# Reversed block and pair order in attention A and the output stages, smaller double-buffered weight staging, and a new split of the gate jobs between filler and tail

A Trainium2 kernel in Tile, reviewed for correctness before it was run.

## The reference

~~~python
import math
import jax, jax.numpy as jnp
from jax import lax
import numpy as np
D_MODEL = 1024
BATCH = 1
SEQ = 2048
DEPTH = 1
CHUNK = 64
Q_BLOCK = 128
ROPE_THETA = 500000.0
ROPE_FRACTION = 4
LN_EPS = 1e-5
A_HEADS = 8
A_HEAD_DIM = 64
A_WIDTH = A_HEADS * A_HEAD_DIM
IDX_HEADS = 8
IDX_DIM = 32
TOPK_MAX = 256
B_HEADS = 4
B_HEAD_DIM = 64
B_WIDTH = B_HEADS * 2 * B_HEAD_DIM
MEM_LEN = 256
C_HEADS = 4
C_HEAD_DIM = 128
C_WIDTH = C_HEADS * C_HEAD_DIM
N_BRANCH = 3
DEEPNORM_ALPHA = (2.0 * DEPTH) ** 0.25
DEEPNORM_BETA = (8.0 * DEPTH) ** -0.25
IN_SPLITS = (
    A_HEADS * A_HEAD_DIM,
    A_HEAD_DIM,
    A_HEAD_DIM,
    A_WIDTH,
    IDX_HEADS * IDX_DIM,
    IDX_DIM,
    IDX_HEADS,
    B_WIDTH,
    B_WIDTH,
    B_WIDTH,
    B_WIDTH,
    C_WIDTH,
    C_WIDTH,
    N_BRANCH * D_MODEL,
)
VALUE_SPLITS = (2, 9)
IN_WIDTH = sum(IN_SPLITS)
kernel_name = 'hybrid_dsa_diffattn_memxattn_deepnorm'
def _split_cols(h, sizes):
    offs = np.cumsum(sizes)[:-1].tolist()
    return jnp.split(h, offs, axis=-1)
def _layer_norm(x, g, b):
    xf = x.astype(jnp.float32)
    mu = jnp.mean(xf, -1, keepdims=True)
    var = jnp.mean(jnp.square(xf - mu), -1, keepdims=True)
    y = (xf - mu) * lax.rsqrt(var + LN_EPS) * g.astype(jnp.float32) + b.astype(jnp.float32)
    return y.astype(x.dtype)
def _partial_rope(x, pos):
    d = x.shape[-1]
    r = d // ROPE_FRACTION
    half = r // 2
    inv = jnp.power(ROPE_THETA, -jnp.arange(half, dtype=jnp.float32) * (2.0 / r))
    ang = pos[:, None] * inv[None, :]
    cos = jnp.cos(ang)[:, None, :]
    sin = jnp.sin(ang)[:, None, :]
    xf = x.astype(jnp.float32)
    x1, x2, xp = xf[..., :half], xf[..., half:r], xf[..., r:]
    out = jnp.concatenate([x1 * cos - x2 * sin, x2 * cos + x1 * sin, xp], axis=-1)
    return out.astype(x.dtype)
def _chunk_limit(t):
    return (t // CHUNK + 1) * CHUNK
def _to_blocks(a, nb):
    a = a.reshape((a.shape[0], nb, Q_BLOCK) + a.shape[2:])
    return jnp.moveaxis(a, 1, 0)
def _from_blocks(a):
    a = jnp.moveaxis(a, 0, 1)
    return a.reshape((a.shape[0], a.shape[1] * a.shape[2]) + a.shape[3:])
def _dsa_attention(q, k, v, iq, ik, iw):
    seq = q.shape[1]
    nb = seq // Q_BLOCK
    n_sel = min(TOPK_MAX, seq // 4)
    key_pos = jnp.arange(seq)
    scale = A_HEAD_DIM ** -0.5
    def block(args):
        j, qb, iqb, iwb = args
        limit = _chunk_limit(j * Q_BLOCK + jnp.arange(Q_BLOCK))
        rel = jax.nn.relu(jnp.einsum('bqhd,bsd->bqhs', iqb, ik).astype(jnp.float32))
        score = jnp.einsum('bqh,bqhs->bqs', iwb.astype(jnp.float32), rel)
        score = jnp.where(key_pos[None, None, :] < limit[None, :, None], score, -jnp.inf)
        _, idx = lax.top_k(score, n_sel)
        ok = idx < limit[None, :, None]
        k_sel = jax.vmap(lambda kk, ii: kk[ii])(k, idx)
        v_sel = jax.vmap(lambda vv, ii: vv[ii])(v, idx)
        logits = jnp.einsum('bqhd,bqkd->bqhk', qb, k_sel).astype(jnp.float32) * scale
        logits = jnp.where(ok[:, :, None, :], logits, -jnp.inf)
        p = jax.nn.softmax(logits, axis=-1).astype(v.dtype)
        return jnp.einsum('bqhk,bqkd->bqhd', p, v_sel)
    out = lax.map(block, (jnp.arange(nb), _to_blocks(q, nb), _to_blocks(iq, nb), _to_blocks(iw, nb)))
    return _from_blocks(out)
def _diff_attention(q, k, v, lam):
    seq = q.shape[1]
    nb = seq // Q_BLOCK
    key_pos = jnp.arange(seq)
    scale = B_HEAD_DIM ** -0.5
    def block(args):
        j, qb = args
        limit = _chunk_limit(j * Q_BLOCK + jnp.arange(Q_BLOCK))
        logits = jnp.einsum('bqhcd,bshcd->bhcqs', qb, k).astype(jnp.float32) * scale
        logits = jnp.where(key_pos[None, :] < limit[:, None], logits, -jnp.inf)
        p = jax.nn.softmax(logits, axis=-1)
        a = (p[:, :, 0] - lam * p[:, :, 1]).astype(v.dtype)
        return jnp.einsum('bhqs,bshe->bqhe', a, v)
    out = lax.map(block, (jnp.arange(nb), _to_blocks(q, nb)))
    return _from_blocks(out)
def _memory_attention(q, mk, mv):
    logits = jnp.einsum('bqhd,bmhd->bhqm', q, mk).astype(jnp.float32) * (C_HEAD_DIM ** -0.5)
    p = jax.nn.softmax(logits, axis=-1).astype(mv.dtype)
    return jnp.einsum('bhqm,bmhd->bqhd', p, mv)
def setup_inputs(seed: int = 0) -> dict:
    key = jax.random.key(seed)
    ks = jax.random.split(key, 16)
    f32 = jnp.float32
    x = jax.random.normal(ks[0], (BATCH, SEQ, D_MODEL), f32)
    mem = jax.random.normal(ks[1], (BATCH, MEM_LEN, D_MODEL), f32)
    ln_in_g = 1.0 + 0.02 * jax.random.normal(ks[2], (D_MODEL,), f32)
    ln_in_b = 0.02 * jax.random.normal(ks[3], (D_MODEL,), f32)
    col_scale = jnp.concatenate([jnp.full((s,), DEEPNORM_BETA if i in VALUE_SPLITS else 1.0, f32)
                                 for i, s in enumerate(IN_SPLITS)])
    w_in = jax.random.normal(ks[4], (DEPTH, D_MODEL, IN_WIDTH), f32) * (D_MODEL ** -0.5) * col_scale
    kv_scale = jnp.concatenate([jnp.ones((C_WIDTH,), f32), jnp.full((C_WIDTH,), DEEPNORM_BETA, f32)])
    w_mem_kv = jax.random.normal(ks[5], (DEPTH, D_MODEL, 2 * C_WIDTH), f32) * (D_MODEL ** -0.5) * kv_scale
    diff_lambda = 0.1 * jax.random.normal(ks[6], (DEPTH, 4, B_HEAD_DIM), f32)
    diff_norm_g = 1.0 + 0.02 * jax.random.normal(ks[7], (DEPTH, 2 * B_HEAD_DIM), f32)
    w_proj_a = jax.random.normal(ks[8], (DEPTH, A_WIDTH, D_MODEL), f32) * (A_WIDTH ** -0.5) * DEEPNORM_BETA
    w_proj_b = jax.random.normal(ks[9], (DEPTH, B_WIDTH, D_MODEL), f32) * (B_WIDTH ** -0.5) * DEEPNORM_BETA
    w_proj_c = jax.random.normal(ks[10], (DEPTH, C_WIDTH, D_MODEL), f32) * (C_WIDTH ** -0.5) * DEEPNORM_BETA
    w_out = jax.random.normal(ks[11], (DEPTH, D_MODEL, D_MODEL), f32) * (D_MODEL ** -0.5) * DEEPNORM_BETA
    ln_g = 1.0 + 0.02 * jax.random.normal(ks[12], (DEPTH, D_MODEL), f32)
    ln_b = 0.02 * jax.random.normal(ks[13], (DEPTH, D_MODEL), f32)
    return {'x': x, 'mem': mem, 'ln_in_g': ln_in_g, 'ln_in_b': ln_in_b, 'w_in': w_in,
            'w_mem_kv': w_mem_kv, 'diff_lambda': diff_lambda, 'diff_norm_g': diff_norm_g,
            'w_proj_a': w_proj_a, 'w_proj_b': w_proj_b, 'w_proj_c': w_proj_c, 'w_out': w_out,
            'ln_g': ln_g, 'ln_b': ln_b}
def reference(x, mem, ln_in_g, ln_in_b, w_in, w_mem_kv, diff_lambda, diff_norm_g,
              w_proj_a, w_proj_b, w_proj_c, w_out, ln_g, ln_b):
    bsz, seq, _ = x.shape
    pos = jnp.arange(seq, dtype=jnp.float32)
    h = _layer_norm(x, ln_in_g, ln_in_b)
    for l in range(DEPTH):
        lam_init = 0.8 - 0.6 * math.exp(-0.3 * l)
        proj = h @ w_in[l]
        (a_q, a_k, a_v, a_gate, i_q, i_k, i_w, b_q, b_k, b_v, b_gate,
         c_q, c_gate, m_gate) = _split_cols(proj, IN_SPLITS)
        a_q = _partial_rope(a_q.reshape(bsz, seq, A_HEADS, A_HEAD_DIM), pos)
        a_k = _partial_rope(a_k[:, :, None, :], pos)[:, :, 0]
        i_q = _partial_rope(i_q.reshape(bsz, seq, IDX_HEADS, IDX_DIM), pos)
        i_k = _partial_rope(i_k[:, :, None, :], pos)[:, :, 0]
        i_w = i_w * ((IDX_HEADS * IDX_DIM) ** -0.5)
        o_a = _dsa_attention(a_q, a_k, a_v, i_q, i_k, i_w).reshape(bsz, seq, A_WIDTH)
        y_a = (o_a * jax.nn.silu(a_gate)) @ w_proj_a[l]
        b_q = _partial_rope(b_q.reshape(bsz, seq, 2 * B_HEADS, B_HEAD_DIM), pos)
        b_k = _partial_rope(b_k.reshape(bsz, seq, 2 * B_HEADS, B_HEAD_DIM), pos)
        b_q = b_q.reshape(bsz, seq, B_HEADS, 2, B_HEAD_DIM)
        b_k = b_k.reshape(bsz, seq, B_HEADS, 2, B_HEAD_DIM)
        b_v = b_v.reshape(bsz, seq, B_HEADS, 2 * B_HEAD_DIM)
        dl = diff_lambda[l].astype(jnp.float32)
        lam = jnp.exp(jnp.sum(dl[0] * dl[1])) - jnp.exp(jnp.sum(dl[2] * dl[3])) + lam_init
        o_b = _diff_attention(b_q, b_k, b_v, lam).astype(jnp.float32)
        o_b = (o_b * lax.rsqrt(jnp.mean(o_b * o_b, -1, keepdims=True) + LN_EPS)
               * diff_norm_g[l].astype(jnp.float32) * (1.0 - lam_init)).astype(h.dtype)
        y_b = (o_b.reshape(bsz, seq, B_WIDTH) * jax.nn.silu(b_gate)) @ w_proj_b[l]
        mk, mv = jnp.split(mem @ w_mem_kv[l], 2, axis=-1)
        mk = mk.reshape(bsz, MEM_LEN, C_HEADS, C_HEAD_DIM)
        mv = mv.reshape(bsz, MEM_LEN, C_HEADS, C_HEAD_DIM)
        o_c = _memory_attention(c_q.reshape(bsz, seq, C_HEADS, C_HEAD_DIM), mk, mv)
        y_c = (o_c.reshape(bsz, seq, C_WIDTH) * jax.nn.silu(c_gate)) @ w_proj_c[l]
        g = jax.nn.sigmoid(m_gate.reshape(bsz, seq, N_BRANCH, D_MODEL))
        merged = g[:, :, 0] * y_a + g[:, :, 1] * y_b + g[:, :, 2] * y_c
        h = _layer_norm(DEEPNORM_ALPHA * h + merged @ w_out[l], ln_g[l], ln_b[l])
    return h
_drawn_inputs = setup_inputs
def setup_inputs(seed=0):
    import zlib
    import numpy as np
    out = dict(_drawn_inputs(seed))
    spreads = {}
    factors = {'mem': 8.0,
     'ln_in_g': 2.759,
     'w_mem_kv': 8.0,
     'diff_lambda': 15.645,
     'diff_norm_g': 64.0,
     'w_proj_a': 8.0,
     'w_proj_c': 8.0,
     'ln_g': 8.346,
     'ln_b': 7.941}
    for name, (base, spread) in spreads.items():
        noise = np.random.default_rng([zlib.crc32(name.encode()), seed]).standard_normal(out[name].shape)
        drawn = base * np.exp(spread * noise) if base else spread * noise
        out[name] = __import__('jax').numpy.asarray(drawn.astype(out[name].dtype))
    for name, factor in factors.items():
        out[name] = (out[name] * factor).astype(out[name].dtype)
    return out
~~~

## The kernel before

This version passed the check below.

Parts that the change does not touch are left out, as marked.

~~~python
import math
from contextlib import ExitStack
import concourse.bass as bass
import concourse.tile as tile
from concourse import mybir
from concourse._compat import with_exitstack
from concourse.masks import make_identity
F32 = mybir.dt.float32
F32R = mybir.dt.float32r
BF16 = mybir.dt.bfloat16
F16 = mybir.dt.float16
I32 = mybir.dt.int32
AF = mybir.ActivationFunctionType
ALU = mybir.AluOpType
AX = mybir.AxisListType
PSUM = bass.MemoryType.PSUM
DRAM = bass.MemoryType.DRAM
S = 2048
D = 1024
NB = S // 128
NP = NB // 2
NQ = NB // 4
KT = D // 128
TOPK = 256
EPS = 1e-5
ALPHA = 2.0 ** 0.25
LAM_INIT = 0.8 - 0.6 * math.exp(0.0)
NEG = -1e30
LOW = -3e38
LAM_MAX = 1e24
PB = 6
EC = 1024
GV = 3
AHEAD = 1
EARLY = 4
WO = (1, 1)
YT = 8
YO = 1
APR = 2
GB = (4, 10)
FILL = (3.2, 0.08)
SQ_SCALE = 2.0 ** -80
SQ_LIM = 3.4028234663852886e38 * SQ_SCALE
C_AQ, C_AK, C_AV, C_AG = 0, 512, 576, 640
C_IQ, C_IK, C_IW = 1152, 1408, 1440
C_BQ, C_BK, C_BV, C_BG = 1448, 1960, 2472, 2984
C_CQ, C_CG, C_MG = 3496, 4008, 4520
IN_W = 7592
W_AI = 424
@with_exitstack
def tile_layer(ctx, tc, x, mem, ln_in_g, ln_in_b, w_in, w_mem_kv, diff_lambda, diff_norm_g,
               w_proj_a, w_proj_b, w_proj_c, w_out, ln_g, ln_b, rope, out):
    nc = tc.nc
    V, A, G, PE, SP = nc.vector, nc.scalar, nc.gpsimd, nc.tensor, nc.sync
    def rows(ap1d, n):
        return bass.AP(tensor=ap1d.tensor, offset=ap1d.offset, ap=[[0, 128], [1, n]])
    def split(H, L, src, eh, el):
        if eh is G:
            G.tensor_scalar(H, src, 1.0, 1.0, op0=ALU.mult, op1=ALU.mult)
        elif eh is A:
            A.copy(H, src)
        else:
            V.tensor_copy(H, src)
        el.tensor_tensor(L, src, H.bitcast(F32), op=ALU.subtract)
    def mm3(ps, lH, lL, rH, rL, start, stop):
        PE.matmul(ps, lH, rH, start=start, stop=False)
        PE.matmul(ps, lH, rL, start=False, stop=False)
        PE.matmul(ps, lL, rH, start=False, stop=stop)
    dr = ctx.enter_context(tc.tile_pool(name="dr", bufs=1, space=DRAM))
    def dram(name, shape, dt=F32):
        return dr.tile(shape, dt, name=name)
    ht_d = [dram(f"ht_d{p}", [128, 2, KT, 256]) for p in range(4)]
    h_d = [dram(f"h_d{b}", [128, D]) for b in range(NB)]
    qa_d = [[dram(f"qa_d{j}_{p}", [2, 256, 256]) for p in range(NP)] for j in range(2)]
    qi_d = [[dram(f"qi_d{j}_{p}", [2, 128, 256]) for p in range(NP)] for j in range(2)]
    ka_d = dram("ka_d", [128, S])
    va_d = dram("va_d", [128, NB, 128])
    ki_d = dram("ki_d", [128, S])
    iw_d = dram("iw_d", [128, NB, 8])
    bias_d = [dram(f"bias_d{b}", [128, (b + 1) * 128], BF16) for b in range(NB)]
    qb_d = [[dram(f"qb_d{j}_{p}", [2, 256, 256]) for p in range(NP)] for j in range(2)]
    kb_d = [[dram(f"kb_d{j}_{q}", [2, 256, 512]) for q in range(NQ)] for j in range(2)]
    vb_d = [[dram(f"vb_d{j}_{p}", [2, 128, 2, 256]) for p in range(NP)] for j in range(2)]
    mk_d = dram("mk_d", [128, 4, 2, 256])
    mv_d = dram("mv_d", [128, 2, 4, 2, 128])
    cq_d = [dram(f"cq_d{q}", [128, 4, 2, 512]) for q in range(NQ)]
    sg_d = [[dram(f"sg_d{r}_{q}", [128, 4, 512]) for q in range(NQ)] for r in range(3)]
    tm_d = [[dram(f"tm_d{r}_{q}", [128, KT, 512]) for q in range(NQ)] for r in range(3)]
    oa_d = [dram(f"oa_d{b}", [128, 512]) for b in range(NB)]
    ob_d = [dram(f"ob_d{b}", [128, 512]) for b in range(NB)]
    mg_d = [dram(f"mg_d{p}", [128, KT, 256]) for p in range(NP)]
    const = ctx.enter_context(tc.tile_pool(name="const", bufs=1))
    idf = const.tile([128, 128], F32, name="idf")
    make_identity(nc, idf)
    idr = const.tile([128, 128], F32R, name="idr")
    V.tensor_copy(idr, idf)
    diag = const.tile([128, 128], F32, name="diag")
    V.memset(diag, 0.0)
    V.memset(diag[0:64, 64:128], NEG)
    mhalf = const.tile([128, 1], F32, name="mhalf")
# ... lines 101 to 104 left out
    def norm_stats(pool, src, n=2):
        st = pool.tile([128, 4, 6], F32, name="st")[:, :n]
        for i in range(n):
            V.bn_stats(st[:, i], src[:, D // n * i:D // n * (i + 1)])
        mv = pool.tile([128, 2], F32, name="mv")
        V.bn_aggr(mv, st)
        rs = pool.tile([128, 1], F32, name="rs")
        rstd_of(pool, rs, mv[:, 1:2], 1.0)
        return mv[:, 0:1], rs
    def rope_apply(pool, view, nh, half, c0, p):
        w = 2 * half
        r = rp[:, 2 * p:2 * p + 2]
        ct = r[:, :, None, c0:c0 + w].to_broadcast([128, 2, nh, w])
        sn = r[:, :, None, c0 + w:c0 + w + half].to_broadcast([128, 2, nh, half])
        sp = r[:, :, None, c0 + w + half:c0 + 2 * w].to_broadcast([128, 2, nh, half])
        t = pool.tile([128, 2, nh, w], F32, name="rt", tag="rt", bufs=2)
        last_rope[0] = G.tensor_tensor(t[:, :, :, :half], view[:, :, :, half:w], sn, op=ALU.mult).ins
        G.tensor_tensor(t[:, :, :, half:w], view[:, :, :, :half], sp, op=ALU.mult)
        G.tensor_tensor(view[:, :, :, :w], view[:, :, :, :w], ct, op=ALU.mult)
        G.tensor_tensor(view[:, :, :, :w], view[:, :, :, :w], t, op=ALU.add)
    def w_view(w, r0, nk, c0, n):
        return bass.AP(tensor=w.tensor, offset=w.offset + r0 * w.shape[-1] + c0,
                       ap=[[w.shape[-1], 128], [128 * w.shape[-1], nk], [1, n]])
    def pool(name, bufs, space=None, side="left"):
        kw = {} if space is None else {"space": space}
        return tc.alloc_tile_pool(name=name, bufs=bufs, side=side, reuse_waits="tile", **kw)
    hTp = pool("hTp", 1)
    H4 = hTp.tile([128, 2, 2, KT, 512], F32R, name="H4")
    early = [True]
    last_rope = [None]
    def hT_of(b):
        return H4[:, b // 4 % 2, :, :, 128 * (b % 4):128 * (b % 4 + 1)]
    dw = pool("dw", 2)
    p1 = pool("p1", 3)
    dp = pool("dp", 2)
# ... lines 140 to 144 left out
    rp = dp.tile([128, NB, 48], F32, name="rp", bufs=1)
    gin = dp.tile([128, D], F32, name="gin", bufs=1)
    bin_ = dp.tile([128, D], F32, name="bin", bufs=1)
    xin = {}
    def load_x(b, pl):
        xin[b] = pl.tile([128, D], F32, name="xt")
        SP.dma_start(xin[b], x[b * 128:(b + 1) * 128, :])
    load_x(0, xp)
    def part_hT(h, xt, i, bank, t0):
        psp, tag, nb = bank
        ps = psp.tile([128, 4, 128], F32, name="psT", tag=tag, bufs=nb)
        for c in range(4):
            PE.transpose(ps[:, c], xt[:, c * 128:(c + 1) * 128], idf)
        split(h[:, 0, 4 * i:4 * i + 4, t0:t0 + 128], h[:, 1, 4 * i:4 * i + 4, t0:t0 + 128], ps, A, V)
    def to_hT(h, xt, banks, t0=0):
        for i in range(2):
            part_hT(h, xt[:, 512 * i:512 * (i + 1)], i, banks[i % len(banks)], t0)
    def prologue(b, banks):
        xt = xin[b]
        mu, rs = norm_stats(p1, xt)
        if b < 8:
            nb = p1.tile([128, 1], F32, name="nb")
            G.tensor_scalar(nb, mu, rs, -1.0, op0=ALU.mult, op1=ALU.mult)
            A.activation(xt, xt, AF.Identity, bias=nb, scale=rs)
        else:
            V.tensor_scalar(xt, xt, mu, rs, op0=ALU.subtract, op1=ALU.mult)
        (V if b < GV else G).tensor_tensor(xt, xt, gin, op=ALU.mult)
        V.tensor_tensor(xt, xt, bin_, op=ALU.add)
        SP.dma_start(h_d[b], xt)
# ... lines 174 to 180 left out
    def heads_out(o, groups, stores):
        n = len(groups)
        e = dp.tile([128, 2, n, 2, 128], F32R, name="de", bufs=4)
        pt = dq2.tile([128, n, 2, 128], F32, name="psT")
        for u, (c0, cn) in enumerate(groups):
            for i in range(2):
                PE.transpose(pt[:cn, u, i], o[:, i, c0:c0 + cn], idf)
        for u0, u1 in ((0, 2),) if groups[-1][1] == 128 else ((0, n - 1), (n - 1, n)):
            cn = groups[u0][1]
            with tc.high_priority():
                split(e[:cn, 0, u0:u1], e[:cn, 1, u0:u1], pt[:cn, u0:u1], A, V)
        ef = e.bitcast(F32)
        for dst, src in stores(ef):
            SP.dma_start(dst, src)
    def load_win(cols, eh=G, el=G, rpool=None):
        w = dw.tile([128, 2, KT, 256], F32R, name="w")
        n = sum(c for _, c in cols)
        for i in range(2):
            if rpool is None:
                raw = dw.tile([128, 4, 256], F32, name="wr", bufs=1)
            else:
                raw = rpool.tile([128, 4, 256], F32, name="wr")
            o0 = 0
            for c0, cn in cols:
                SP.dma_start(raw[:, :, o0:o0 + cn], w_view(w_in, i * 512, 4, c0, cn))
                o0 += cn
            split(w[:, 0, 4 * i:4 * i + 4, :n], w[:, 1, 4 * i:4 * i + 4, :n], raw[:, :, :n], eh, el)
        return w
    def dense(kind, half, cols, idx, w=None):
        n = sum(c for _, c in cols)
        if w is None:
            w = load_win(cols, A if early[0] else G)
        for p in range(4 * half, 4 * half + 4):
            ps = dqs.tile([128, 2, 256], F32, name="dps")
            for i in range(2):
                h = hT_of(2 * p + i)
                for k in range(KT):
                    mm3(ps[:, i, :n], h[:, 0, k], h[:, 1, k], w[:, 0, k, :n], w[:, 1, k, :n], k == 0, k == KT - 1)
            with tc.high_priority():
                emit(kind, idx, p, ps, n)
    def gate_steps(kind, half, c0, idx):
        w = load_win([(c0, 256)])
        for q in range(2 * half, 2 * half + 2):
            for g in range(2):
                c = slice(g * 128, (g + 1) * 128)
                ps = dqs.tile([128, 512], F32, name="dps")
                for k in range(KT):
                    mm3(ps, w[:, 0, k, c], w[:, 1, k, c], H4[:, q % 2, 0, k], H4[:, q % 2, 1, k], k == 0, k == KT - 1)
                    if k == KT - 1:
                        with tc.high_priority():
                            emit_gate(kind, idx, g, q, ps)
                    yield 0.69
    def dense_ai01(half):
        W = []
        for i in range(2):
            if half == 0 and i:
                w = xw.tile([128, 2, 4, W_AI], F32R, name="w1", bufs=1)
            else:
                w = dw.tile([128, 2, KT, 256], F32R, name="w")
                w = w.rearrange("p a k c -> p (a k c)")[:, :8 * W_AI].rearrange("p (a k c) -> p a k c", a=2, k=4)
            W.append(w)
            for c0, cols in ((0, [(C_AK, 128), (C_IQ, 128)]), (256, [(C_IQ + 128, W_AI - 256)])):
                n = sum(c for _, c in cols)
                raw = dw.tile([128, 4, 256], F32, name="wr", bufs=1)
                o0 = 0
                for a0, an in cols:
                    SP.dma_start(raw[:, :, o0:o0 + an], w_view(w_in, i * 512, 4, a0, an))
                    o0 += an
                split(w[:, 0, :, c0:c0 + n], w[:, 1, :, c0:c0 + n], raw[:, :, :n], A if half == 0 else G, G)
        for p in range(4 * half, 4 * half + 4):
            ps = [dqs.tile([128, 512], F32, name="dps") for _ in range(2)]
            for a in range(2):
                for i in range(2):
                    h = hT_of(2 * p + i)
                    for k in range(4):
                        kk = 4 * a + k
                        mm3(ps[i][:, :W_AI], h[:, 0, kk], h[:, 1, kk], W[a][:, 0, k], W[a][:, 1, k], kk == 0, kk == KT - 1)
            with tc.high_priority():
                o = [dw.tile([128, 2, 256], F32, name="do", bufs=3) for _ in range(2)]
# ... lines 260 to 265 left out
    def emit_gate(kind, idx, g, q, ps):
        if kind == "cq":
            for a in range(2):
                o = dw.tile([128, 512], F32R, name="do", bufs=3)
                if a == 0:
                    A.copy(o, ps)
                    H = o
                else:
                    V.tensor_tensor(o, ps, H.bitcast(F32), op=ALU.subtract)
                SP.dma_start(cq_d[q][:, 2 * idx + g, a], o.bitcast(F32))
            return
        r, j = idx
        o = dw.tile([128, 512], F32, name="do", bufs=3)
        A.activation(o, ps, AF.Tanh, scale=0.5)
        if kind == "sg":
            V.scalar_tensor_tensor(o, o, 1.0, ps, op0=ALU.add, op1=ALU.mult)
        SP.dma_start((sg_d if kind == "sg" else tm_d)[r][q][:, 2 * j + g], o)
    def emit(kind, idx, p, ps, n, o=None):
        if kind != "bv" and o is None:
            o = dw.tile([128, 2, 256], F32, name="do", bufs=3)
        if kind == "bv":
            v = dp.tile([128, 2, 2, 2, 128], F32R, name="de", bufs=4)
            with tc.high_priority():
                for i in range(2):
                    pv = ps[:, i].rearrange("p (h d) -> p h d", d=128)
                    split(v[:, :, i, 0], v[:, :, i, 1], pv, A, V)
            SP.dma_start(vb_d[idx][p].rearrange("h p i e -> p h (i e)"),
                         v.bitcast(F32).rearrange("p h i a d -> p h (i a d)"))
            return
        if ps is not None:
            with tc.high_priority():
                A.copy(o[:, :, :n], ps[:, :, :n])
        tok = slice(256 * p, 256 * p + 256)
        if kind in ("aq", "bq", "bk"):
            v = o.rearrange("p i (h d) -> p i h d", d=64)
            rope_apply(dp, v, 4, 8, 0, p)
            if kind == "bk":
                dst = kb_d[idx][p // 2][:, :, 256 * (p % 2):256 * (p % 2) + 256]
            else:
                dst = {"aq": qa_d, "bq": qb_d}[kind][idx][p]
            heads_out(o, [(0, 128), (128, 128)],
                      lambda e: [(dst.rearrange("a (u p) t -> p (a u) t", u=2), e.rearrange("p a u i t -> p (a u) (i t)"))])
        elif kind == "ai0":
            va = o[:, :, 64:128]
            vt = dp.tile([128, 2, 2, 64], F32R, name="vt", bufs=1)
            split(vt[:, :, 0], vt[:, :, 1], va, V, V)
            SP.dma_start(va_d[:, 2 * p:2 * p + 2], vt.bitcast(F32).rearrange("p i a d -> p i (a d)"))
            vk = o[:, :, 0:64].rearrange("p i (h d) -> p i h d", d=64)
# ... lines 314 to 319 left out
        else:
# ... lines 321 to 326 left out
            iwt = dp.tile([128, 2, 8], F32, name="iwt")
            V.tensor_scalar(iwt, o[:, :, 160:168], 1.0 / 16.0, None, op0=ALU.mult)
            SP.dma_start(iw_d[:, 2 * p:2 * p + 2], iwt)
    def dense_ai(half):
        for j in range(2):
            dense("aq", half, [(C_AQ + 256 * j, 256)], j, W0 if half == 0 and j == 0 else None)
        early[0] = False
        dense_ai01(half)
    def dense_b(half):
        for kind, c0 in (("bk", C_BK), ("bv", C_BV), ("bq", C_BQ)):
            for j in range(2):
                dense(kind, half, [(c0 + 256 * j, 256)], j)
    JOBS = [("cq", C_CQ + 256 * j, j) for j in range(2)]
    JOBS += [("sg", c0 + 256 * j, (r, j)) for r, c0 in ((1, C_BG), (2, C_CG), (0, C_AG)) for j in range(2)]
    JOBS += [("tm", C_MG + 1024 * r + 256 * j, (r, j)) for r in (1, 2, 0) for j in range(4)]
    def gates(half, jobs, between=()):
        between = list(between)
        for i, (kind, c0, idx) in enumerate(jobs):
            yield from gate_steps(kind, half, c0, idx)
            if between:
                between.pop(0)()
# ... lines 348 to 351 left out
    def mem_setup():
        hm.append(mp.tile([128, 2, KT, 256], F32R, name="hm"))
        for t in range(2):
            for i in range(2):
                xt = dw.tile([128, 512], F32, name="do", bufs=3)
                SP.dma_start(xt, mem[t * 128:(t + 1) * 128, 512 * i:512 * (i + 1)])
                part_hT(hm[0], xt, i, (dqs, "dps", 2), 128 * t)
    def dense_mem(j):
        w = dw.tile([128, 2, KT, 256], F32R, name="w")
        for i in range(2):
            raw = dw.tile([128, 4, 256], F32, name="wr", bufs=1)
            SP.dma_start(raw, w_view(w_mem_kv, i * 512, 4, 256 * j, 256))
            split(w[:, 0, 4 * i:4 * i + 4], w[:, 1, 4 * i:4 * i + 4], raw, G, G)
        ps = dqs.tile([128, 2, 256], F32, name="dps")
        for i in range(2):
            c = slice(i * 128, (i + 1) * 128)
            if j < 2:
                for k in range(KT):
                    mm3(ps[:, i], w[:, 0, k, c], w[:, 1, k, c], hm[0][:, 0, k], hm[0][:, 1, k], k == 0, k == KT - 1)
            else:
                for k in range(KT):
                    mm3(ps[:, i], hm[0][:, 0, k, c], hm[0][:, 1, k, c], w[:, 0, k], w[:, 1, k], k == 0, k == KT - 1)
        for i in range(2):
            o = dw.tile([128, 2, 256], F32R, name="do", bufs=3)
            if j < 2:
                split(o[:, 0], o[:, 1], ps[:, i], A, V)
                SP.dma_start(mk_d[:, 2 * j + i], o.bitcast(F32))
            else:
                h0 = 2 * (j - 2)
                ov = o.rearrange("p a (h d) -> p (a h d)", d=128).rearrange("p (h a d) -> p h a d", h=2, a=2)
                pv = ps[:, i].rearrange("p (h d) -> p h d", d=128)
                split(ov[:, :, 0], ov[:, :, 1], pv, A, V)
                SP.dma_start(mv_d[:, i, h0:h0 + 2].rearrange("p h a d -> p (h a d)"),
                             o.bitcast(F32).rearrange("p a c -> p (a c)"))
# ... lines 386 to 401 left out
    KI = {}
    def load_ki(half):
        for p in range(4 * half, 4 * half + 4):
            KI[p] = tk.tile([128, 256], F32R, name=f"KI{p}")
            SP.dma_start(KI[p].bitcast(F32), ki_d[:, p * 256:(p + 1) * 256])
    ones = tk.tile([128, 1], BF16, name="ones")
    V.memset(ones, 1.0)
    sgn = tk.tile([128, 14], I32, name="sgn")
    V.memset(sgn, -2 ** 31)
    def topk_group(blocks):
# ... lines 412 to 415 left out
        for b in sorted(blocks, reverse=True):
            L = (b + 1) * 128
            cost = {0: (L * 1.04 + 130), 1: L * 0.833 + 280}
            e = 0 if load[0] + cost[0] <= load[1] + cost[1] else 1
            load[e] += cost[e]
            on_act[b] = e
        sall = tk.tile([128, sum(b + 1 for b in blocks) * 128], F32, name="sall")
        off = 0
        for b in blocks:
            L = (b + 1) * 128
            s = sc[b] = sall[:, off:off + L]
            off += L
            QI = []
            for j in range(2):
                qi = tk.tile([128, 4, 128], F32R, name="qi", bufs=3)
# ... lines 431 to 434 left out
            iw = tk.tile([128, 8], F32, name="iw", bufs=2)
            SP.dma_start(iw, iw_d[:, b])
            unit = 0
            for h in range(8):
                for c0 in range(0, L, 512):
                    cn = min(512, L - c0)
                    ps = tq.tile([128, 512], F32, name="ips")
                    for e0 in range(0, cn, 256):
                        en = min(256, cn - e0)
                        PE.matmul(ps[:, e0:e0 + en], QI[h // 4][:, h % 4], KI[(c0 + e0) // 256][:, :en], start=True, stop=True)
                    if unit % 2 == 0:
                        rt = tk.tile([128, 2, 512], F32, name="ir", bufs=3)
                    r = rt[:, unit % 2]
                    unit += 1
                    A.activation(r[:, :cn], ps[:, :cn], AF.Relu)
                    if h == 0:
                        V.tensor_scalar(s[:, c0:c0 + cn], r[:, :cn], iw[:, h:h + 1], None, op0=ALU.mult)
                    else:
                        V.scalar_tensor_tensor(s[:, c0:c0 + cn], r[:, :cn], iw[:, h:h + 1], s[:, c0:c0 + cn],
                                               op0=ALU.mult, op1=ALU.add)
            V.memset(s[0:64, L - 64:L], LOW)
        def small(name, dt=F32):
            return tk.tile([128, 8], dt, name=name)[:, :n]
# ... lines 458 to 460 left out
        for i, b in enumerate(blocks):
            V.memset(lim[:, i:i + 1], float((b + 1) * 128 - (2 * TOPK if on_act[b] else TOPK)))
        flip = small("flip", I32)
        thr = small("thr", I32)
        cnt = small("cnt")
        bit = small("bit", I32)
        ja = tk.tile([128, S], BF16, name="ja", tag="ir", bufs=3)
        jd = tk.tile([128, S], BF16, name="jd", tag="ir", bufs=3)
        pf = tk.tile([128, S], F16, name="pf", tag="ir", bufs=3)
# ... lines 470 to 473 left out
        def count(i, b, t, op, dst):
            L = (b + 1) * 128
# ... lines 476 to 478 left out
        for p in range(31, -1, -1):
# ... lines 480 to 484 left out
            for i, b in enumerate(blocks):
                L = (b + 1) * 128
                if on_act[b]:
                    A.activation(ja[:, :L], sc[b], AF.Sign, bias=thr.bitcast(F32)[:, i:i + 1], scale=-1.0,
                                 accum_out=cnt[:, i:i + 1])
                else:
                    count(i, b, thr, ALU.is_lt, cnt)
            V.tensor_tensor(bit, cnt, lim, op=ALU.is_le)
# ... lines 493 to 515 left out
        for i, b in enumerate(blocks):
            L = (b + 1) * 128
# ... lines 518 to 544 left out
    gnb = const.tile([128, 1], F32, name="gnb")
    SP.dma_start(gnb, diff_norm_g.rearrange("(p o) -> p o", o=1))
    V.tensor_scalar(gnb, gnb, 0.5 * (1.0 - LAM_INIT), None, op0=ALU.mult)
    dl = p1.tile([128, 2, 2, 64], F32, name="dl", bufs=1)
    SP.dma_start(dl.rearrange("p a b c -> p (a b c)"), rows(diff_lambda, 256))
    dlp = p1.tile([128, 2, 64], F32, name="dlp", bufs=1)
    V.tensor_tensor(dlp, dl[:, :, 0, :], dl[:, :, 1, :], op=ALU.mult)
    ds2 = const.tile([128, 2], F32, name="ds2")
    V.tensor_reduce(ds2, dlp, axis=AX.X, op=ALU.add)
    de = const.tile([128, 2], F32, name="de")
    V.tensor_scalar(ds2, ds2, 87.0, None, op0=ALU.min)
    A.activation(de, ds2, AF.Exp)
    nlam = const.tile([128, 1], F32, name="nlam")
# ... lines 558 to 567 left out
    def logit_chunk(q, k, b, c0, P, acc, bias, third=False):
        L = (b + 1) * 128
        cn = min(512, L - c0)
        turn[0] += 1
        if third and turn[0] % 3 == 0:
            ps = bs.tile([128, 512], F32, name="lgx")
        else:
            ps = lgp.tile([128, 512], F32, name="lg")
# ... lines 576 to 584 left out
        if n0 < cn:
            V.tensor_tensor_reduce(P[:, L - 128:L], ps[:, n0:cn], diag, scale=-0.125, scalar=-LOW,
                                   op0=ALU.add, op1=ALU.min, accum_out=acc())
    def attn_logits(q, kt, b, P, mx, col, bias):
        L = (b + 1) * 128
# ... lines 590 to 596 left out
    KG, VG = {}, {}
    def load_k(hd, g):
        kg = KG[hd, g] = bp.tile([128, 2, 512], F32R, name="kg", bufs=4)
# ... lines 600 to 603 left out
    def load_v(hd, g):
        vg = VG[hd, g] = bp.tile([128, 4, 256], F32R, name="vg", bufs=4)
        for i in range(2):
            SP.dma_start(vg.bitcast(F32)[:, 2 * i:2 * i + 2], vb_d[hd // 2][2 * g + i][hd % 2])
    Q = {}
    def load_q(hd, p):
        qp = Q[hd, p] = bp.tile([128, 2, 2, 256], F32R, name="bq")
# ... lines 611 to 615 left out
    class unit_b:
        def __init__(self, hd, b):
            self.hd, self.b = hd, b
            self.slots = 1 if b < 8 else 2
        def logits(self):
            hd, b = self.hd, self.b
            L = (b + 1) * 128
# ... lines 623 to 625 left out
            mx = bp.tile([128, 2, 6], F32, name="mx", bufs=4)
            nm = bp.tile([128, 2], F32, name="nm", bufs=4)
            sm = self.sm = bp.tile([128, 2], F32, name="sm", bufs=5)
            if b < 8:
                both = bp.tile([128, 2, 1024], F32, name="P", bufs=PB)
            P = self.P = []
            for c in range(2):
                p = both[:, c] if b < 8 else bp.tile([128, S], F32, name="P", bufs=PB)
# ... lines 634 to 647 left out
        def mix(self):
            b, sm, P = self.b, self.sm, self.P
            L = (b + 1) * 128
            rc = self.rc = bp.tile([128, 2], F32, name="rc", bufs=5)
            V.reciprocal(rc, sm)
            cf = bp.tile([128, 1], F32, name="cf")
# ... lines 654 to 657 left out
        def values(self):
            hd, b = self.hd, self.b
            P = self.P
            o_ps = self.o_ps = bs.tile([128, 2, 128], F32, name="ops")
# ... lines 662 to 668 left out
            for k0 in range(0, b + 1, 4):
                kn = min(4, b + 1 - k0)
                pt = bs.tile([128, 4, 128], F32, name="pt", bufs=2)
                for i in range(kn):
                    PE.transpose(pt[:, i], P[0][:, (k0 + i) * 128:(k0 + i + 1) * 128], idf)
                pr = bp.tile([128, 2, 4, 128], F32R, name="pr")
                split(pr[:, 0, :kn], pr[:, 1, :kn], pt[:, :kn], A, V)
                yield
                if before is not None:
                    av(*before)
                    yield
# ... lines 680 to 683 left out
            self.oh = bp.tile([128, 128], F32, name="oh")
            A.copy(self.oh, o_ps[:, 1])
            yield
        def store(self):
            hd, b, oh = self.hd, self.b, self.oh
            o = bp.tile([128, 128], F32, name="o")
            V.tensor_tensor(o, self.o_ps[:, 0], oh, op=ALU.add)
            ss = bp.tile([128, 1], F32, name="ss")
            V.scalar_tensor_tensor(oh, o, SQ_SCALE, o, op0=ALU.mult, op1=ALU.mult, accum_out=ss)
            rs = bp.tile([128, 1], F32, name="rsb")
            kp = bp.tile([128, 1], F32, name="kp")
# ... lines 695 to 703 left out
    for p in range(4):
        with tc.high_priority():
            reload(p)
    run(gates(0, JOBS[:GB[0]]))
    fill = gates(0, JOBS[GB[0]:GB[0] + GB[1]])
    owed = [0.0]
    def pump(us):
        owed[0] += us
        while owed[0] > 0:
            t = next(fill, None)
            if t is None:
                return
            owed[0] -= t
    for g in range(3, -1, -1):
        load_k(0, g)
        load_v(0, g)
    units = [unit_b(hd, b) for hd in range(4) for b in range(NB - 1, -1, -1)]
    with tc.manual_schedule(engines={PE.engine}):
        for _ in units[0].logits():
            pump(0.5)
        units[0].mix()
        ahead = 1
        for i, u in enumerate(units):
# ... lines 727 to 734 left out
            j = 0
            nxt = units[i + 1] if i + 1 < len(units) else None
            for t, _ in enumerate(u.values()):
                pump(share / m)
                while (j + 1) * m <= (t + 1) * n:
                    next(lg)
                    j += 1
                if t == m // 2 and nxt is not None and nxt not in new:
                    nxt.mix()
            for _ in lg:
# ... lines 745 to 752 left out
    KA = apl.tile([128, S], F32R, name="KA2", bufs=1)
    SP.dma_start(KA.bitcast(F32), ka_d)
    VA = apl.tile([128, NB, 128], F32R, name="VA2", bufs=1)
    SP.dma_start(VA.bitcast(F32), va_d)
    def attn_a(b):
        L = (b + 1) * 128
        Q = []
        for j in range(2):
            q = apl.tile([128, 4, 2, 128], F32R, name="aq")
# ... lines 762 to 767 left out
        if b >= 2:
            bias = apl.tile([128, S], BF16, name="bias", bufs=1)
            SP.dma_start(bias[:, :L], bias_d[b])
        ne = -(-L // EC)
        sm = apl.tile([128, 8, ne], F32, name="asm")
        ss = apl.tile([128, 8], F32, name="ass")
        o = apl.tile([128, 8, 64], F32, name="ao", bufs=1)
        rc = apl.tile([128, 8], F32, name="arc")
        for h4 in range(2):
            os = apl.tile([128, 4, 128], F32, name="os")
            for h2 in range(2):
                mx = apl.tile([128, 2, 6], F32, name="amx")
                nm = apl.tile([128, 2], F32, name="anm")
                P = []
                for e in range(2):
                    hd = 4 * h4 + 2 * h2 + e
                    p = apl.tile([128, S], F32, name="AP", bufs=4)
                    P.append(p)
                    nch = attn_logits((Q[h4][:, hd % 4, 0], Q[h4][:, hd % 4, 1]), lambda c0, cn: KA[:, c0:c0 + cn], b, p, mx, e, bias)
                    V.tensor_reduce(nm[:, e:e + 1], mx[:, e, :nch], axis=AX.X, op=ALU.min)
                    for i, c0 in enumerate(range(0, L, EC)):
# ... lines 789 to 791 left out
                o_ps = aps.tile([128, 2, 128], F32, name="aops", tag="ao")
                for k0 in range(0, b + 1, 2):
                    kn = min(2, b + 1 - k0)
                    pt = aps.tile([128, 2, 2, 128], F32, name="apt", bufs=2)
# ... lines 796 to 798 left out
                    pr = apl.tile([128, 2, 2, 2, 128], F32R, name="apr", bufs=APR)
                    split(pr[:, 0, :kn], pr[:, 1, :kn], pt[:, :kn], A, V)
                    for i in range(kn):
                        for a in range(2):
# ... lines 803 to 806 left out
            ot = aps.tile([128, 4, 2, 64], F32, name="ot", tag="ao")
# ... lines 808 to 812 left out
            V.tensor_reduce(oo, ot.rearrange("p h a d -> p h d a"), axis=AX.X, op=ALU.add)
            V.tensor_tensor(oo, oo, rc[:, 4 * h4:4 * h4 + 4, None].to_broadcast([128, 4, 64]), op=ALU.mult)
        SP.dma_start(oa_d[b], o.rearrange("p h d -> p (h d)"))
    for b in [7, 0, 6, 1, 5, 2, 4, 3, 8, 9, 10, 11, 12, 13, 14, 15]:
        attn_a(b)
    run(fill)
    mp = pool("mp", 1)
    run(gates(0, JOBS[GB[0] + GB[1]:], [mem_setup] + [(lambda j=j: dense_mem(j)) for j in range(4)]))
    mp.release()
    dqs.release()
    dw.release()
    yp = pool("yp", 2)
    yw = pool("yw", YT)
    yq = pool("yq", 1, PSUM)
    def load_w(dst, raws, rname, w, k0, rbufs=None):
        out = []
        for k in range(4):
            t = dst[:, k]
            for n in range(2):
                c = slice(512 * n, 512 * n + 512)
                raw = raws.tile([128, 512], F32, name=rname, bufs=rbufs)
                SP.dma_start(raw, w_view(w, (k0 + k) * 128, 1, 512 * n, 512)[:, 0])
                split(t[:, 0, c], t[:, 1, c], raw, A, V)
            out.append(t)
        return out
    def gated(pool, psp, pname, o, s, r, b, oT):
        t = slice(128 * (b % 2), 128 * (b % 2) + 128)
        SP.dma_start(s, sg_d[r][b // 4][:, :, 128 * (b % 4):128 * (b % 4) + 128])
        ps = psp.tile([128, 4, 128], F32, name=pname, bufs=2 if pname == "cps" else 1)
        for c in range(4):
            PE.transpose(ps[:, c], o[:, c * 128:(c + 1) * 128], idf)
        with tc.high_priority():
            V.scalar_tensor_tensor(s, ps, gnb if r == 1 else 0.5, s, op0=ALU.mult, op1=ALU.mult)
            A.copy(oT[:, 0, :, t], s)
            G.tensor_tensor(oT[:, 1, :, t], s, oT[:, 0, :, t].bitcast(F32), op=ALU.subtract)
    def branch(psp, w, oT, u, t, bufs):
        y = psp.tile([128, 2, 256], F32, name="yps", bufs=bufs)
# ... lines 850 to 855 left out
    HW = H4.rearrange("p q a k t -> p q (a k t)").rearrange("p q (k a c) -> p q k a c", k=4, a=2)
    wb = load_w(HW[:, 0], yw, "yt", w_proj_b, 0)
    wc = load_w(HW[:, 1], yw, "yt", w_proj_c, 0)
    mkT = yp.tile([128, 4, 2, 256], F32R, name="mkT", bufs=1)
    SP.dma_start(mkT.bitcast(F32), mk_d)
    mv = yp.tile([128, 2, 4, 2, 128], F32R, name="mv", bufs=1)
    SP.dma_start(mv.bitcast(F32), mv_d)
    CS = 128.0 ** -0.5
    def attn_c(b, oT):
        t0 = 128 * (b % 2)
        tok = slice(t0, t0 + 128)
        s = yp.tile([128, 4, 128], F32, name="ys")
        tok4 = slice(128 * (b % 4), 128 * (b % 4) + 128)
        SP.dma_start(s, sg_d[2][b // 4][:, :, tok4])
        mx = yp.tile([128, 4], F32, name="cmx")
        sm = yp.tile([128, 4], F32, name="csm")
        rc = yp.tile([128, 4], F32, name="crc")
        for g in range(2):
            cqT = yp.tile([128, 2, 2, 128], F32R, name="cqT")
            SP.dma_start(cqT.bitcast(F32), cq_d[b // 4][:, 2 * g:2 * g + 2, :, tok4])
            ps = yq.tile([128, 2, 256], F32, name="cps", bufs=2)
# ... lines 877 to 881 left out
            P = yp.tile([128, 2, 256], F32, name="cP")
# ... lines 883 to 890 left out
            pt = yq.tile([128, 2, 2, 128], F32, name="cps", bufs=2)
# ... lines 892 to 894 left out
            pr = yp.tile([128, 2, 2, 2, 128], F32R, name="cpr", bufs=1)
            split(pr[:, :, :, 0], pr[:, :, :, 1], pt, A, V)
            po = yq.tile([128, 2, 2, 128], F32, name="cps", bufs=2)
            for e in range(2):
# ... lines 899 to 903 left out
            oo = yp.tile([128, 2, 128], F32, name="co", tag="cP")
# ... lines 905 to 909 left out
    def gated_b(p, oT):
        for b in (2 * p, 2 * p + 1):
            o = yp.tile([128, 512], F32, name="yo", bufs=YO)
            SP.dma_start(o, ob_d[b])
            gated(yp, yq, "cps", o, yp.tile([128, 4, 128], F32, name="ys"), 1, b, oT)
# ... lines 915 to 917 left out
    for p in range(NP):
        T = []
        for r, w, mix in ((1, wb, gated_b), (2, wc, gated_c)):
            oT = yp.tile([128, 2, 4, 256], F32R, name="yoT")
            mix(p, oT)
            for u in range(4):
                t = yw.tile([128, 2, 256], F32, name="yt")
# ... lines 925 to 937 left out
    def stage1(p, acc):
        oT = fs.tile([128, 2, 4, 256], F32R, name="yoT")
        for b in (2 * p, 2 * p + 1):
            o = fs.tile([128, 512], F32, name="fo")
            SP.dma_start(o, oa_d[b])
            gated(fs, fqr, "gT", o, fs.tile([128, 4, 128], F32, name="ys", bufs=1), 0, b, oT)
        for u in range(4):
            t = fs.tile([128, 2, 256], F32, name="ft")
# ... lines 946 to 949 left out
    def accs(ap, bufs):
        return [ap.tile([128, 2, 256], F32, name="facc", bufs=bufs) for _ in range(4)]
    wo = []
    for p in range(EARLY):
        acc = accs(fs, 3)
        stage1(p, acc)
        for u in range(4):
            SP.dma_start(mg_d[p][:, 2 * u:2 * u + 2], acc[u])
        if p == WO[0]:
            wo += load_w(HW[:, 1], fs, "facc", w_out, 0, 3)
        if p == WO[1]:
            wo += load_w(fw.tile([128, 4, 2, D], F32R, name="wo2"), fs, "facc", w_out, 4, 3)
    aps.release()
    lgp.release()
# ... lines 964 to 966 left out
    gln = fp.tile([128, D], F32, name="gln", bufs=1)
    SP.dma_start(gln, rows(ln_g, D))
    bln = fp.tile([128, D], F32, name="bln", bufs=1)
    SP.dma_start(bln, rows(ln_b, D))
    MT = {}
    def ready(p):
        if p >= NP:
            return
        acc = accs(fp, 4)
        if p < EARLY:
            for u in range(4):
                SP.dma_start(acc[u], mg_d[p][:, 2 * u:2 * u + 2])
        else:
            stage1(p, acc)
        MT[p] = fp.tile([128, 2, KT, 256], F32R, name="fmT", bufs=AHEAD + 1)
        for u in range(4):
            H, L = (MT[p][:, a, 2 * u:2 * u + 2] for a in range(2))
            A.activation(H, acc[u], AF.Copy, scale=0.5)
            V.scalar_tensor_tensor(L, acc[u], 0.5, H.bitcast(F32), op0=ALU.mult, op1=ALU.subtract)
    def stage2(b):
        hh = fp.tile([128, D], F32, name="fh", bufs=3)
        SP.dma_start(hh, h_d[b])
        mT = MT[b // 2][:, :, :, 128 * (b % 2):128 * (b % 2) + 128]
        nz = 4 if b == NB - 1 else 2
        for n in range(nz):
            c = slice(n * (D // nz), (n + 1) * (D // nz))
            z = fq.tile([128, 512], F32, name="fz")[:, :D // nz]
            for k in range(KT):
                mm3(z, mT[:, 0, k], mT[:, 1, k], wo[k][:, 0, c], wo[k][:, 1, c], k == 0, k == KT - 1)
            V.scalar_tensor_tensor(hh[:, c], hh[:, c], ALPHA, z, op0=ALU.mult, op1=ALU.add)
        mu, rs = norm_stats(fp, hh, nz)
        if b < NB - 1:
            V.tensor_scalar(hh, hh, mu, rs, op0=ALU.subtract, op1=ALU.mult)
            G.tensor_tensor(hh, hh, gln, op=ALU.mult)
            V.tensor_tensor(hh, hh, bln, op=ALU.add)
# ... lines 1002 to 1007 left out
    for p in range(AHEAD):
        ready(p)
    for p in range(NP):
        ready(p + AHEAD)
        stage2(2 * p)
        stage2(2 * p + 1)
    fq.release()
    fp.release()
    fqr.release()
# ... lines 1017 to 1019 left out
_INS = ['x', 'mem', 'ln_in_g', 'ln_in_b', 'w_in', 'w_mem_kv', 'diff_lambda', 'diff_norm_g', 'w_proj_a', 'w_proj_b',
        'w_proj_c', 'w_out', 'ln_g', 'ln_b']
_OUT = (1, S, D)
def _rope_table():
# ... lines 1024 to 1027 left out
    for r in (16, 8):
        half = r // 2
        e = -np.arange(half, dtype=np.float32) * np.float32(2.0 / r)
        inv = np.power(np.float64(500000.0), e.astype(np.float64)).astype(np.float32)
        ang = (pos[:, None] * inv[None, :]).astype(np.float64)
# ... lines 1033 to 1036 left out
def kernel(**inputs):
# ... lines 1038 to 1043 left out
    arrays, args = {}, []
    shapes = {'x': (S, D), 'mem': (256, D), 'w_in': (D, IN_W), 'w_mem_kv': (D, D), 'diff_lambda': (256,),
              'diff_norm_g': (128,), 'w_proj_a': (512, D), 'w_proj_b': (512, D), 'w_proj_c': (512, D),
              'w_out': (D, D), 'ln_g': (D,), 'ln_b': (D,)}
    for name in _INS:
# ... lines 1049 to 1052 left out
        args.append(nc.dram_tensor(f"in_{name}_dram", a.shape, _mybir.dt.from_np(a.dtype), kind="ExternalInput").ap())
    a = _rope_table()
    arrays["in_rope_dram"] = a
    args.append(nc.dram_tensor("in_rope_dram", a.shape, _mybir.dt.from_np(a.dtype), kind="ExternalInput").ap())
    args.append(nc.dram_tensor("out_0_dram", (S, D), F32, kind="ExternalOutput").ap())
# ... lines 1058 to 1062 left out
~~~

## The change

The change keeps the tensor engine fed. Raw weights are staged in two half-size buffers so that the next load overlaps the high/low split, and two more gate jobs become filler for attention B, with a larger first pump. Attention A now runs from the longest block down. The output stages follow through `PORD`, so they start on the pairs whose inputs are ready first and the finer-grained tail falls on the last block processed.

~~~diff
--- before.py
+++ after.py
@@ -32,13 +32,15 @@
 EC = 1024
 GV = 3
 AHEAD = 1
 EARLY = 4
+PORD = list(range(NP - 1, -1, -1))
+LAST = 2 * PORD[-1] + 1
 WO = (1, 1)
 YT = 8
 YO = 1
 APR = 2
-GB = (4, 10)
+GB = (4, 12)
 FILL = (3.2, 0.08)
 SQ_SCALE = 2.0 ** -80
 SQ_LIM = 3.4028234663852886e38 * SQ_SCALE
 C_AQ, C_AK, C_AV, C_AG = 0, 512, 576, 640
@@ -194,18 +196,16 @@
             SP.dma_start(dst, src)
     def load_win(cols, eh=G, el=G, rpool=None):
         w = dw.tile([128, 2, KT, 256], F32R, name="w")
         n = sum(c for _, c in cols)
-        for i in range(2):
-            if rpool is None:
-                raw = dw.tile([128, 4, 256], F32, name="wr", bufs=1)
-            else:
-                raw = rpool.tile([128, 4, 256], F32, name="wr")
+        m = 2 if rpool is None else 4
+        for i in range(0, KT, m):
+            raw = (rpool or dw).tile([128, m, 256], F32, name="wr", bufs=2)
             o0 = 0
             for c0, cn in cols:
-                SP.dma_start(raw[:, :, o0:o0 + cn], w_view(w_in, i * 512, 4, c0, cn))
+                SP.dma_start(raw[:, :, o0:o0 + cn], w_view(w_in, i * 128, m, c0, cn))
                 o0 += cn
-            split(w[:, 0, 4 * i:4 * i + 4, :n], w[:, 1, 4 * i:4 * i + 4, :n], raw[:, :, :n], eh, el)
+            split(w[:, 0, i:i + m, :n], w[:, 1, i:i + m, :n], raw[:, :, :n], eh, el)
         return w
     def dense(kind, half, cols, idx, w=None):
         n = sum(c for _, c in cols)
         if w is None:
@@ -240,14 +240,15 @@
                 w = w.rearrange("p a k c -> p (a k c)")[:, :8 * W_AI].rearrange("p (a k c) -> p a k c", a=2, k=4)
             W.append(w)
             for c0, cols in ((0, [(C_AK, 128), (C_IQ, 128)]), (256, [(C_IQ + 128, W_AI - 256)])):
                 n = sum(c for _, c in cols)
-                raw = dw.tile([128, 4, 256], F32, name="wr", bufs=1)
-                o0 = 0
-                for a0, an in cols:
-                    SP.dma_start(raw[:, :, o0:o0 + an], w_view(w_in, i * 512, 4, a0, an))
-                    o0 += an
-                split(w[:, 0, :, c0:c0 + n], w[:, 1, :, c0:c0 + n], raw[:, :, :n], A if half == 0 else G, G)
+                for k in (0, 2):
+                    raw = dw.tile([128, 2, 256], F32, name="wr", bufs=2)
+                    o0 = 0
+                    for a0, an in cols:
+                        SP.dma_start(raw[:, :, o0:o0 + an], w_view(w_in, i * 512 + k * 128, 2, a0, an))
+                        o0 += an
+                    split(w[:, 0, k:k + 2, c0:c0 + n], w[:, 1, k:k + 2, c0:c0 + n], raw[:, :, :n], A if half == 0 else G, G)
         for p in range(4 * half, 4 * half + 4):
             ps = [dqs.tile([128, 512], F32, name="dps") for _ in range(2)]
             for a in range(2):
                 for i in range(2):
@@ -358,11 +359,12 @@
                 part_hT(hm[0], xt, i, (dqs, "dps", 2), 128 * t)
     def dense_mem(j):
         w = dw.tile([128, 2, KT, 256], F32R, name="w")
         for i in range(2):
-            raw = dw.tile([128, 4, 256], F32, name="wr", bufs=1)
-            SP.dma_start(raw, w_view(w_mem_kv, i * 512, 4, 256 * j, 256))
-            split(w[:, 0, 4 * i:4 * i + 4], w[:, 1, 4 * i:4 * i + 4], raw, G, G)
+            for k in (4 * i, 4 * i + 2):
+                raw = dw.tile([128, 2, 256], F32, name="wr", bufs=2)
+                SP.dma_start(raw, w_view(w_mem_kv, k * 128, 2, 256 * j, 256))
+                split(w[:, 0, k:k + 2], w[:, 1, k:k + 2], raw, G, G)
         ps = dqs.tile([128, 2, 256], F32, name="dps")
         for i in range(2):
             c = slice(i * 128, (i + 1) * 128)
             if j < 2:
@@ -718,10 +720,11 @@
         load_k(0, g)
         load_v(0, g)
     units = [unit_b(hd, b) for hd in range(4) for b in range(NB - 1, -1, -1)]
     with tc.manual_schedule(engines={PE.engine}):
+        pump(10.0)
         for _ in units[0].logits():
-            pump(0.5)
+            pump(1.0)
         units[0].mix()
         ahead = 1
         for i, u in enumerate(units):
             new = []
@@ -812,9 +815,9 @@
             oo = o[:, 4 * h4:4 * h4 + 4]
             V.tensor_reduce(oo, ot.rearrange("p h a d -> p h d a"), axis=AX.X, op=ALU.add)
             V.tensor_tensor(oo, oo, rc[:, 4 * h4:4 * h4 + 4, None].to_broadcast([128, 4, 64]), op=ALU.mult)
         SP.dma_start(oa_d[b], o.rearrange("p h d -> p (h d)"))
-    for b in [7, 0, 6, 1, 5, 2, 4, 3, 8, 9, 10, 11, 12, 13, 14, 15]:
+    for b in range(NB - 1, -1, -1):
         attn_a(b)
     run(fill)
     mp = pool("mp", 1)
     run(gates(0, JOBS[GB[0] + GB[1]:], [mem_setup] + [(lambda j=j: dense_mem(j)) for j in range(4)]))
@@ -949,16 +952,17 @@
             V.tensor_tensor(acc[u], acc[u], t, op=ALU.add)
     def accs(ap, bufs):
         return [ap.tile([128, 2, 256], F32, name="facc", bufs=bufs) for _ in range(4)]
     wo = []
-    for p in range(EARLY):
+    for i in range(EARLY):
+        p = PORD[i]
         acc = accs(fs, 3)
         stage1(p, acc)
         for u in range(4):
             SP.dma_start(mg_d[p][:, 2 * u:2 * u + 2], acc[u])
-        if p == WO[0]:
+        if i == WO[0]:
             wo += load_w(HW[:, 1], fs, "facc", w_out, 0, 3)
-        if p == WO[1]:
+        if i == WO[1]:
             wo += load_w(fw.tile([128, 4, 2, D], F32R, name="wo2"), fs, "facc", w_out, 4, 3)
     aps.release()
     lgp.release()
     apl.release()
@@ -968,13 +972,14 @@
     SP.dma_start(gln, rows(ln_g, D))
     bln = fp.tile([128, D], F32, name="bln", bufs=1)
     SP.dma_start(bln, rows(ln_b, D))
     MT = {}
-    def ready(p):
-        if p >= NP:
+    def ready(i):
+        if i >= NP:
             return
+        p = PORD[i]
         acc = accs(fp, 4)
-        if p < EARLY:
+        if i < EARLY:
             for u in range(4):
                 SP.dma_start(acc[u], mg_d[p][:, 2 * u:2 * u + 2])
         else:
             stage1(p, acc)
@@ -986,17 +991,17 @@
     def stage2(b):
         hh = fp.tile([128, D], F32, name="fh", bufs=3)
         SP.dma_start(hh, h_d[b])
         mT = MT[b // 2][:, :, :, 128 * (b % 2):128 * (b % 2) + 128]
-        nz = 4 if b == NB - 1 else 2
+        nz = 4 if b == LAST else 2
         for n in range(nz):
             c = slice(n * (D // nz), (n + 1) * (D // nz))
             z = fq.tile([128, 512], F32, name="fz")[:, :D // nz]
             for k in range(KT):
                 mm3(z, mT[:, 0, k], mT[:, 1, k], wo[k][:, 0, c], wo[k][:, 1, c], k == 0, k == KT - 1)
             V.scalar_tensor_tensor(hh[:, c], hh[:, c], ALPHA, z, op0=ALU.mult, op1=ALU.add)
         mu, rs = norm_stats(fp, hh, nz)
-        if b < NB - 1:
+        if b != LAST:
             V.tensor_scalar(hh, hh, mu, rs, op0=ALU.subtract, op1=ALU.mult)
             G.tensor_tensor(hh, hh, gln, op=ALU.mult)
             V.tensor_tensor(hh, hh, bln, op=ALU.add)
             SP.dma_start(out[b * 128:(b + 1) * 128, :], hh)
@@ -1008,10 +1013,10 @@
     for p in range(AHEAD):
         ready(p)
     for p in range(NP):
         ready(p + AHEAD)
-        stage2(2 * p)
-        stage2(2 * p + 1)
+        stage2(2 * PORD[p])
+        stage2(2 * PORD[p] + 1)
     fq.release()
     fp.release()
     fqr.release()
     fs.release()
~~~

## The check

The check is the build for the chip, then a run in the instruction-level simulator with its race detector on. The run must end, and the outputs must be finite and agree with the reference within bounds. The ways it can end:

A. it passes
B. a data race: two accesses to the same memory (SBUF, PSUM or DRAM) that nothing orders, a PSUM bank conflict among them
C. a semaphore race: a wait that different increments can meet, or an increment or clear that is not ordered with a wait and can change what the wait sees
D. deadlock or hang: instructions wait on each other for ever, whether the build finds the cycle, the simulator stops, or the run times out
E. NaN or inf turns up in an output or on the way
F. wrong values: finite, but they differ from the reference by more than the check allows
G. a read of memory that was never written or still holds another tile's data, or an access out of bounds
H. the build refuses the kernel: no space, an operand or instruction that the hardware rules do not allow, or a check of the builder such as low-precision accumulation
I. the chip stops the program with an error

## The review, before the run

**Job accounting (least trusted).** `JOBS` has 2 "cq", 6 "sg" and 12 "tm" entries, 20 in all.
- Before, `GB = (4, 10)` left `JOBS[14:]`, six jobs, for the tail call. Now `GB = (4, 12)` leaves `JOBS[16:]`, four jobs.
- The gate outputs themselves are complete: 4 + 12 + 4 = 20, and `run(fill)` drains the filler before the tail.

The tail call also carries five callbacks: `[mem_setup] + [(lambda j=j: dense_mem(j)) for j in range(4)]`. `gates` pops one callback after each job: `if between: between.pop(0)()`.
- Six jobs consumed all five callbacks.
- Four jobs consume `mem_setup`, `dense_mem(0)`, `dense_mem(1)` and `dense_mem(2)`. `dense_mem(3)` runs only if something flushes the rest after the loop.
- No flush is visible. Lines 348 to 351 are hidden, but `run` and `hm` must also be defined before use. A three-line `run` plus `hm = []` fills exactly those four lines.

If `dense_mem(3)` is skipped, `h0 = 2 * (j - 2)` never takes the value 2. Then `mv_d[:, i, 2:4]` is unwritten for both `i`.
- `SP.dma_start(mv.bitcast(F32), mv_d)` still reads the whole tensor, and unwritten simulator memory is NaN.
- Heads 2 and 3 of attention C multiply by it for every block. Branch C's projection contracts over all heads, and, if nothing stops the run before that, `w_out` then spreads the NaN over every output row.
- The keys are safe, since j = 0 and 1 write all four rows of `mk_d`.
- Nothing waits on the missing write, so the symptom is NaN and not a hang.

**Weight staging.** Safe.
- `wr` in `dw` was one 4 KiB slot per partition and is now two of 2 KiB. All three visible users say `bufs=2`.
- `load_win` covers k-tiles 0 to 7 with `w_view(w_in, i * 128, m, ...)`. `dense_ai01` uses `i * 512 + k * 128`, and `dense_mem` uses k = 0, 2, 4, 6. Source rows and destination slices match in each.
- Each raw slot is freed by its own split, which needs only an older `w` slot, so there is no cycle.
- With `rpool`, the explicit `bufs=2` could cost space if that pool's default was 1. This is a small risk.

**`pump(10.0)` under the manual PE order.** About 15 steps of 0.69 precede the first logits. They depend on reloaded `H4`, on `w` and on `dps`, all traced earlier. Partial accumulation across a yield already existed and keeps its own `dps` tile. Safe.

**Attention A order.** Each block writes its own `oa_d[b]` and, for b >= 2, reads its own `bias_d[b]`. `AP` and `bias` are allocated at width S, and the visible bias load and reduction loops stop at L. Largest-first adds no unwritten reads.

**`PORD` bookkeeping.** `PORD` is 7..0.
- Early indices 0 to 3 handle pairs 7, 6, 5 and 4 and store `mg_d[p]`. `ready(i)` tests `i < EARLY` and loads the same pairs.
- `MT[p]` is keyed by pair and `stage2` reads `MT[b // 2]`. `AHEAD + 1` = 2 buffers suffice for this order.
- `LAST` = 2·0 + 1 = 1 is the final block, and both uses of `NB - 1` in the visible part of `stage2` changed. `st` has four slots for `nz` = 4.
- `WO` compares against the index, so `w_out` still loads on the second early trip, after branch C finished with `HW[:, 1]`.

**Races and numerics.** All new accesses go through tracked tiles, with no hand-made ordering. In the weight staging the arithmetic per element is unchanged, since splitting a copy in two does not alter values.

The main uncertainty is a possible hidden flush, which would make the change pass. The second is whether the unwritten read is reported as such or as NaN.

Chances: A 0.21, B 0.01, C 0.01, D 0.03, E 0.49, F 0.03, G 0.17, H 0.04, I 0.01.

Forecast: E

## The result

The version produced NaN or inf.

~~~text
NonfiniteError: mv_d_170 has 131072 nan elements, 50%
~~~

## The repair

A later version passed the same check. Against the failing version:

~~~diff
--- before.py
+++ after.py
@@ -33,19 +33,19 @@
 GV = 3
 AHEAD = 1
 EARLY = 4
 PORD = list(range(NP - 1, -1, -1))
 LAST = 2 * PORD[-1] + 1
 WO = (1, 1)
 YT = 8
 YO = 1
 APR = 2
-GB = (4, 12)
+GB = (4, 11)
 FILL = (3.2, 0.08)
 SQ_SCALE = 2.0 ** -80
 SQ_LIM = 3.4028234663852886e38 * SQ_SCALE
 C_AQ, C_AK, C_AV, C_AG = 0, 512, 576, 640
 C_IQ, C_IK, C_IW = 1152, 1408, 1440
 C_BQ, C_BK, C_BV, C_BG = 1448, 1960, 2472, 2984
 C_CQ, C_CG, C_MG = 3496, 4008, 4520
 IN_W = 7592
 W_AI = 424
~~~

## Why

The fault is the changed constant `GB = (4, 12)`, read together with the tail call `run(gates(0, JOBS[GB[0] + GB[1]:], [mem_setup] + [(lambda j=j: dense_mem(j)) for j in range(4)]))`. The call itself is unchanged, but its job list became shorter than its callback list.

`JOBS` holds 2 "cq" jobs, 3 × 2 "sg" jobs and 3 × 4 "tm" jobs, 20 in all. With `GB = (4, 10)` the tail was `JOBS[14:]`, six jobs. With `GB = (4, 12)` it is `JOBS[16:]`, four jobs.

`gates` runs one callback after each job, through `if between:` and `between.pop(0)()`. The callbacks number five: `mem_setup` and `dense_mem(j)` for j = 0 to 3. Counting the trips of the four-job tail:
- after the first job, `mem_setup` runs;
- after the second, `dense_mem(0)`;
- after the third, `dense_mem(1)`;
- after the fourth, `dense_mem(2)`.

The loop then ends with `dense_mem(3)` still in the list. The lines after the loop are left out, but the result shows that nothing there made up for it.

In `dense_mem`, j = 0 and 1 write `mk_d`, while j = 2 and 3 write `mv_d[:, i, h0:h0 + 2]` with `h0 = 2 * (j - 2)`. So j = 2 writes heads 0 and 1, and j = 3 would have written heads 2 and 3.

`mv_d` is `[128, 2, 4, 2, 128]`, which is 262,144 elements. The missing part is 128 × 2 × 2 × 2 × 128 = 131,072 elements, exactly half. That is the tool's message to the element: "mv_d_170 has 131072 nan elements, 50%". The simulator fills memory that was never written with NaN, so those NaN are absent writes and not the product of arithmetic. The consumer is `SP.dma_start(mv.bitcast(F32), mv_d)`, which loads the whole tensor for branch C.

The repair is the single line `GB = (4, 11)`. The tail becomes `JOBS[15:]`, five jobs, so all five callbacks are popped and `dense_mem(3)` writes heads 2 and 3. This is a cure: the missing projection is now computed. All 20 gate jobs are still issued, as 4 + 11 + 5. The repair leaves the coupling in place, with exactly one job per callback and no slack.

The repair keeps the half-size `wr` buffers, `pump(10.0)`, the new block order in attention A, and `PORD` with `LAST`. That version passes, so none of these caused the failure.

The evidence does not settle at which point the check noticed the NaN, whether at the load of `mv_d` or in a scan of tensors. It also does not show how far the NaN would have spread.

## On a chip

Yes, by the code: the memory values of heads 2 and 3 would never be computed, and branch C would load whatever bytes `mv_d` held, so the result would be wrong unless those bytes happened to be right. The NaN itself comes from the simulator's fill; nothing shown says what those DRAM bytes would hold on a chip, or that the chip would raise an error.

## The review in hindsight

The review forecast E and named the cause. The deciding step was to slice `JOBS` with the new `GB`, find four jobs, and set them against the five callbacks popped by `if between: between.pop(0)()`. It then followed the dropped `dense_mem(3)` through `h0` to `mv_d[:, i, 2:4]`, which matches in size the half that the tool reports as NaN.

The first of the two doubts it kept was a possible flush in lines 348 to 351. It argued from the need to define `run` and `hm` that little room was left for one. That was an inference about lines left out above, and it was marked as the main uncertainty; the result confirms that no flush took effect.

One statement goes further than the run shows. The review says that `w_out` "spreads the NaN over every output row", while the message names only `mv_d`. The code makes the spread plausible, but it was not needed for the forecast and was not seen. Its entries on staging, `PORD` and the attention A order agree with the repair, which leaves all of those lines in place and passes.

## What to carry to other kernels

When a change moves work between two parts of a schedule, look for other work that rides on the trip count of either part, such as callbacks popped one per trip. Count trips against callbacks with real numbers, because a surplus callback under `if between:` is dropped without any error at that line. Also check that every slice of each scratch tensor that is read has a writer that still runs. In the simulator, a NaN count that is an exact fraction of a tensor can then point to the writer that is missing.
